# A change to a kernel

A Trainium2 kernel in Tile. Each change is traced through the code before it is run; then its result is given, and at the end why.

## The inputs

From the reference program:

~~~python
D_MODEL = 1024
BATCH = 1
SEQ = 512
DEPTH = 2
HEAD_DIM = 128
ROT_DIM = HEAD_DIM // 4
ROPE_THETA = 500000.0
DIL_PAIRS = ((128, 1), (512, 4), (2048, 16))
N_GROUPS = len(DIL_PAIRS)
A_HEADS = D_MODEL // HEAD_DIM
A_WIDTH = A_HEADS * HEAD_DIM
A_QKV = N_GROUPS * A_WIDTH
B_HEADS = D_MODEL // HEAD_DIM
B_KEY = 128
B_VAL = 128
B_WIDTH = B_HEADS * B_VAL
CHUNK = 64
MEM_LEN = 256
MEM_HEADS = 4
MEM_WIDTH = MEM_HEADS * HEAD_DIM
MIX_WIDTH = A_WIDTH + MEM_WIDTH
IN_A = 3 * A_QKV + MEM_WIDTH + MIX_WIDTH
IN_B = 3 * B_HEADS * B_KEY + MEM_WIDTH + MIX_WIDTH
N_A_LAYERS = (DEPTH + 1) // 2
N_B_LAYERS = DEPTH // 2
EPS = 1e-6
ATTN_SCALE = 1.0 / math.sqrt(HEAD_DIM)
GRID_W = 64
CTX_LEN = 256
HEAD_DIM_2 = 64
ROPE_BASE = 10000.0
NORM_EPS = 1e-6
NEG_INF = -1e30
Q_BLOCK = 128
DIFF_HEADS = 4
DIFF_WIDTH = DIFF_HEADS * 2 * HEAD_DIM_2
NA_HEADS = 8
NA_WIDTH = NA_HEADS * HEAD_DIM_2
NA_MAX_ROWS = 8
NA_COLS = 16
AB_Q_COLS = DIFF_WIDTH + NA_WIDTH
GQA_HEADS = 16
def setup_inputs(seed=0):
    out = dict(first_inputs(seed))
    for name, value in second_inputs(seed + 1).items():
        if name != "x":
            out[name + "_2"] = value
    return out
def setup_inputs(seed=0):
    import zlib
    import numpy as np
    out = dict(_drawn_inputs(seed))
    spreads = {}
    factors = {'q_gain_a': 8.0,
     'k_gain_a': 8.0,
     'mem_norm_gain': 8.0,
     'mem_q_gain': 8.0,
     'mem_k_gain': 8.0,
     'norm_g_2': 8.0,
     'diff_lambda_2': 23.491,
     'diff_sub_g_2': 31.535,
     'na_rpb_2': 8.0,
     'attn_sinks_2': 8.0,
     'final_g_2': 32.052}
    for name, (base, spread) in spreads.items():
        noise = np.random.default_rng([zlib.crc32(name.encode()), seed]).standard_normal(out[name].shape)
        drawn = base * np.exp(spread * noise) if base else spread * noise
        out[name] = jnp.asarray(drawn.astype(out[name].dtype))
    for name, factor in factors.items():
        out[name] = (out[name] * factor).astype(out[name].dtype)
    return out
~~~

## The kernel

This version passes the check below. Parts that the changes do not touch are left out, as marked.

~~~python
import heapq
import math
from contextlib import ExitStack
import numpy as np
import concourse.bass as bass
import concourse.tile as tile
from concourse import mybir
F32 = mybir.dt.float32
F32R = mybir.dt.float32r
I32 = mybir.dt.int32
U8 = mybir.dt.uint8
AF = mybir.ActivationFunctionType
ALU = mybir.AluOpType
AX = mybir.AxisListType
PSUM = bass.MemoryType.PSUM
DRAM = bass.MemoryType.DRAM
D = 1024
S = 512
NT = 4
KC = 8
EPS = 1e-6
NEG = -1e30
def _constants():
    p = np.arange(128)
    c = {}
    c["ident"] = np.eye(128)
    j = np.arange(256)
    dist = 128 + p[:, None] - j[None, :]
    c["mask0"] = np.where((dist >= 0) & (dist <= 128), 0.0, NEG)
    dd = p[:, None] - p[None, :]
    c["mask1"] = np.where(dd >= 0, 0.0, NEG)
    c["mask2"] = np.where((dd >= 0) & (dd % 4 == 0), 0.0, NEG)
    c["invf"] = np.tile((500000.0 ** (-np.arange(0, 32, 2, dtype=np.float32) / np.float32(32))).astype(np.float32), (128, 1))
    c["tri"] = (p[:, None] <= p[None, :]) * 1.0
    c["sfx"] = (p[:, None] > p[None, :]) * 1.0
    d = np.arange(128)
    rot = np.zeros((128, 128))
    lo = d[d % 32 < 16]
    rot[lo + 16, lo] = -1.0
    rot[lo, lo + 16] = 1.0
    c["rot"] = rot
    cols, off, parts = {}, 0, []
    for k, v in c.items():
        cols[k] = (off, v.shape[1])
        off += v.shape[1]
        parts.append(v.astype(np.float32))
    return np.concatenate(parts, axis=1), cols
CST, CCOL = _constants()
LEVELS = (64, 32, 16, 8, 4, 2, 1)
def _axial():
    t = np.arange(S)
    inv = np.float32(10000.0) ** (-np.arange(16, dtype=np.float32) / np.float32(16))
    ar = (t // 64).astype(np.float32)[:, None] * inv
    ac = (t % 64).astype(np.float32)[:, None] * inv
    ang = np.concatenate([ar, ar, ac, ac], axis=-1).astype(np.float32)
    cs = np.stack([np.cos(ang).T, np.sin(ang).T], axis=1).astype(np.float32)
    return np.ascontiguousarray(np.concatenate([cs, cs], axis=0)).reshape(128, 2 * S)
AXIAL = _axial()
BLO = (0, 0, 1, 2)
BHI = (2, 3, 4, 4)
BOFF = (0, 256, 640, 1024)
def _swa_mask():
    i = np.arange(128)[:, None]
    j = np.arange(384)[None, :]
    return np.where(np.abs(i - (j - 128)) <= 128, 0.0, NEG).astype(np.float32)
def _na_index():
    q = np.arange(128)
    out = []
    for i in (0, 1, 3):
        qc, qr = 16 * i + q // 8, q % 8
        k = np.arange(BLO[i] * 128, BHI[i] * 128)
        kc, kr = k // 8, k % 8
        st = np.clip(qc - 8, 0, 48)
        ok = (kc[None, :] >= st[:, None]) & (kc[None, :] < st[:, None] + 16)
        dr = kr[None, :] - qr[:, None] + 7
        dc = np.clip(kc[None, :] - qc[:, None] + 15, 0, 30)
        out.append(np.where(ok, dr * 31 + dc, 465))
    return np.concatenate(out, axis=1)
NA_INDEX = _na_index()
NA_OFF = (0, 256, 256, 640)
FPARTS = ((0, 6), (6, 12), (12, 18), (18, 22))
def _level_masks():
    s = np.arange(128)[:, None]
    t = np.arange(128)[None, :]
    m = [((s // (2 * b) == t // (2 * b)) & (s % (2 * b) < b))[:, np.arange(128) % (2 * b) >= b] for b in LEVELS] + [s == t]
    return np.concatenate(m, axis=1).astype(np.float32)
LMASK = _level_masks()
MANUAL = False
AHEAD = 2
WBUFS = (3, 3)
HOLD = 2
N4, N2 = 17, 21
DWAIT, DSTEP, BSTEP, BWAIT, INFLIGHT = 5.0, 2.5, 1.2, 4.0, 2
XWAIT = 2.7
KORD2 = (4, 5, 6, 7, 0, 1, 2, 3)
def _pieces(w, cols):
    k, n = w.shape[0], len(cols)
    kp = 1024 // n
    return np.ascontiguousarray(w[:, cols].reshape(k // 128 // kp, kp, 128, n).transpose(0, 2, 1, 3)).reshape(-1, 128, 1024)
def _chunks(w, *cols):
    return np.concatenate([_pieces(w, np.asarray(c)) for c in cols])
KORD = (8, 9, 10, 11, 0, 1, 2, 3, 4, 5, 6, 7)
def layout(inp):
    f = {k: np.asarray(v) for k, v in inp.items()}
    a = np.arange
    cat = np.concatenate
    o = {}
    o["cst"] = CST
    o["lmask"] = LMASK
    o["x"] = f["x"][0]
    o["mem"] = f["mem"][0]
    pos = f["positions"][0]
    o["pos"] = np.ascontiguousarray(cat([pos.reshape(4, 128).T, pos.reshape(128, 4)], axis=1))
    col = lambda g: g.reshape(-1, 8, 128).transpose(2, 0, 1)
    o["gcols"] = np.ascontiguousarray(cat([col(f["norm_gain"]), col(f["mem_norm_gain"]), col(f["norm_g_2"])], axis=1))
    wa = f["w_in_a"][0]
    cols = [a(9216, 9728)]
    for b in range(4):
        h = b * 256 + a(256)
        for g in range(3):
            cols.append(cat([g * 1024 + h, 3072 + g * 1024 + h]))
        cols.append(cat([6144 + 1024 + h, 6144 + 2048 + h]))
        cols.append(6144 + h)
    cols += [9728 + 1024 + a(512), 9728 + a(512), 9728 + 512 + a(512)]
    o["wA"] = _chunks(wa, *cols)
    rows = cat([k * 128 + a(128) for k in KORD])
    o["wOA"] = _chunks(f["w_out_a"][0][rows], a(512), 512 + a(512))
    o["wMKV"] = cat([_chunks(f["w_mem_kv"][l], a(512), 512 + a(512)) for l in range(2)])
    qk = np.stack([f["q_gain_a"][0], f["k_gain_a"][0]], axis=0)
    o["gA_row"] = np.ascontiguousarray(qk[:, :, 0:32]).reshape(1, 192)
    o["gA_col"] = np.ascontiguousarray(qk.reshape(6, 128).T)
    o["gM_col"] = np.ascontiguousarray(np.stack([f["mem_q_gain"], f["mem_k_gain"]], axis=1).reshape(4, 128).T)
    wb = f["w_in_b"][0]
    cols = []
    for b in range(4):
        h = b * 256 + a(256)
        cols += [cat([1024 + h, 2048 + h]), h]
    cols += [3072 + a(512), 3584 + 1024 + a(512), 3584 + a(512), 3584 + 512 + a(512)]
    o["wB"] = _chunks(wb, *cols)
    o["wOB"] = _chunks(f["w_out_b"][0][rows], a(512), 512 + a(512))
    o["lbl"] = np.ascontiguousarray(f["lb_logits"].reshape(2, 4, 256).transpose(1, 0, 2)).reshape(4, 512)
    o["gB_col"] = np.ascontiguousarray(f["o_gain_b"][0].reshape(128, 1))
    aw = f["ada_w_2"]
    o["wADA"] = np.ascontiguousarray(aw.reshape(2, 8, 128, 6, 1024).transpose(0, 3, 1, 2, 4)).reshape(96, 128, 1024)
    ab = f["ada_b_2"].reshape(2, 6, 4, 256)
    abp = np.zeros((2, 6, 4, 32, 256), np.float32)
    abp[:, :, :, 0:2] = ab[:, :, :, None]
    o["bADA"] = abp.reshape(12, 128, 256)
    cc = np.stack([f["c_2"][0], f["c_ctx_2"]], axis=0)
    o["cc"] = np.ascontiguousarray(cc.reshape(2, 8, 128).transpose(2, 1, 0)).reshape(128, 16)
    o["ctx"] = f["ctx_2"][0]
    o["axial"] = AXIAL
    o["swa"] = _swa_mask()
    o["final_g"] = f["final_g_2"].reshape(1, 1024)
    o["lam"] = f["diff_lambda_2"].reshape(1, 256)
    o["gS_col"] = np.ascontiguousarray(f["diff_sub_g_2"].reshape(128, 1))
    o["sinks"] = f["attn_sinks_2"].reshape(1, 16)
    rpb = f["na_rpb_2"][0].reshape(8, 465)
    rpb = cat([rpb, np.full((8, 1), NEG, np.float32)], axis=1)
    o["nab"] = np.ascontiguousarray(rpb[:, NA_INDEX])
    wab = f["w_in_ab_2"][0]
    cols = []
    for q0, k0, v0 in ((512, 2048, 2560), (0, 1024, 1536)):
        cols.append(v0 + a(512))
        for h in range(4):
            cols.append(cat([c + h * 128 + a(128) for c in (q0, k0)]))
    o["wAB"] = _chunks(wab, *cols)
    o["wOAB"] = _chunks(f["w_out_ab_2"][0].reshape(8, 128, 1024)[list(KORD2)].reshape(1024, 1024), a(512), 512 + a(512))
    row = []
    for gp in range(2):
        for hq in range(4):
            for g in (2 * gp, 2 * gp + 1):
                row.append((4 * g + hq) * 64 + a(64))
    row = cat(row)
    o["wC"] = _chunks(f["w_in_c_2"][0], 1024 + a(512), *row.reshape(8, 128))
    o["wOC"] = _chunks(f["w_out_c_2"][0][row], a(512), 512 + a(512))
    for l in range(2):
# ... lines 178 to 180 left out
        o[f"wG{l}"] = cat([_pieces(w2[p0 * 128:p1 * 128], ch * 512 + a(512)) for p0, p1 in FPARTS for ch in range(2)])
# ... lines 182 to 188 left out
class Builder:
# ... lines 190 to 207 left out
    def poll(self):
        go = True
        while go:
            go = False
            for w in list(self.waits):
                if w[0]():
                    self.waits.remove(w)
# ... lines 215 to 253 left out
    def mm3(self, out, sh, sl, mh, ml, start, stop):
        self.mm(out, sh, mh, start, False)
        self.mm(out, sh, ml, False, False)
        self.mm(out, sl, mh, False, stop)
# ... lines 258 to 327 left out
    def act(self, get, kc, p):
        self.until(lambda: get() is not None and kc in get().lo)
        return (get().hi if p == 0 else get().lo)[kc]
    def tok(self, get, t, done, c0=0, w=512, ncols=512, stat=None):
        stat = stat or self.nat
        return Bank([128, w], [(lambda pt: pt, lambda kc, kk, p, W: stat(self.act(get, kc, p), t),
                                lambda kc, kk, p, W: W[p][:, kk * ncols + c0:kk * ncols + c0 + w])], done)
    def tok2(self, get, t, done, c0=0, ncols=256):
        reg = [(lambda pt, a=a: pt[:, a], lambda kc, kk, p, W, a=a: self.nat(self.act(get, kc, p), t + a),
                lambda kc, kk, p, W: W[p][:, kk * ncols + c0:kk * ncols + c0 + 256]) for a in range(2)]
        return Bank([128, 2, 256], reg, done)
    def feat(self, get, c0, done, ncols=512):
        return Bank([128, S], [(lambda pt: pt, lambda kc, kk, p, W: W[p][:, kk * ncols + c0:kk * ncols + c0 + 128],
                                lambda kc, kk, p, W: self.act(get, kc, p))], done)
    def feat2(self, get, cs, done, ncols=256):
        reg = [(lambda pt, a=a: pt[:, a], lambda kc, kk, p, W, c=c: W[p][:, kk * ncols + c:kk * ncols + c + 128],
                lambda kc, kk, p, W: self.act(get, kc, p)) for a, c in enumerate(cs)]
# ... lines 345 to 362 left out
    def norm_new(self, nt, g, sh, where, outs):
        N = Split()
        N.nt, N.g, N.sh, N.where, N.outs = nt, g, sh, where, outs
        N.ss, N.xn, N.n = self.sm([128, nt, 2], f"nss{nt}"), {}, 0
        return N
    def norm_half(self, N, t, ch, xs):
        junk = self.s2([128, 512], name="junk")
        self.nc.scalar.activation(out=junk, in_=xs, func=AF.Square, accum_out=N.ss[:, t, ch:ch + 1])
    def norm_row(self, N, t, xh):
# ... lines 372 to 375 left out
        for ch in range(2):
            xn = self.s2([128, 512], name="xn")
            if ch == 0:
                nc.scalar.activation(out=xn, in_=xh[ch], func=AF.Copy, scale=r)
            else:
                nc.vector.tensor_scalar(out=xn, in0=xh[ch], scalar1=r, scalar2=None, op0=ALU.mult)
            N.xn[t, ch] = xn
# ... lines 383 to 427 left out
    def norm_load(self, srcs, first=False):
        nc = self.nc
        xs = []
        for t, src in enumerate(srcs):
# ... lines 432 to 435 left out
            else:
                x = [self.s2([128, 512], name="xin") for _ in range(2)]
                for ch in range(2):
                    nc.scalar.dma_start(out=x[ch], in_=src[:, ch * 512:(ch + 1) * 512])
            xs.append(x)
        return xs
    def norm_in(self, srcs, g, sh, where, xs=None):
        hT = Split()
        N = self.norm_new(len(srcs), g, sh, where, hT)
        xs = xs or self.norm_load(srcs)
        for t, x in enumerate(xs):
            for ch in range(2):
                self.norm_half(N, t, ch, x[ch])
# ... lines 449 to 470 left out
    def setup(self):
        nc = self.nc
        self.ada_i, self.mods, self.modc = 0, {}, {}
# ... lines 474 to 527 left out
    def ada_end(self, l, v, acc):
        nc = self.nc
        if v % 3 == 2:
            m = self.dram.tile([128, 256], F32, name=f"mod{l}{v}", tag=f"mod{l}{v}")
            nc.scalar.dma_start(out=m, in_=acc)
            self.mods[l, v] = m
# ... lines 534 to 544 left out
    def gate_row(self, l, r, v, ch):
        t = self.s2([128, 2, 256], name="gate")
        src = self.mods[l, v].rearrange("(j u) c -> j u c", u=32)[2 * ch:2 * ch + 2, r, :]
        self.nc.scalar.dma_start(out=t, in_=src.partition_broadcast(128))
        return t.rearrange("p a c -> p (a c)")
# ... lines 550 to 584 left out
        st = {"n": 0}
# ... lines 586 to 608 left out
        st = {}
# ... lines 610 to 686 left out
    def plan_out(self, name, norm, before):
        st = {"x": {}}
        def start(ch):
            if ch == 0:
# ... lines 691 to 698 left out
            return [self.tok(lambda: self.yT, t, lambda pt, t=t: done(ch, t, pt)) for t in range(NT)]
        def done(ch, t, pt):
            x, N = st["x"][t], st["N"]
            xs = x[:, ch * 512:(ch + 1) * 512]
            self.nc.vector.tensor_tensor(out=xs, in0=pt, in1=xs, op=ALU.add)
            if N is not None:
                self.norm_half(N, t, ch, xs)
            if ch == 1:
# ... lines 707 to 709 left out
        for ch in range(2):
            self.chunk(name, 6 * ch, 6, 2, lambda ch=ch: start(ch), hold=HOLD * ch)
# ... lines 712 to 756 left out
    def rotate(self, tk, gr, i):
        nc = self.nc
        T = self.CS[gr]
        sl = slice(2 * i, 2 * i + 2)
        ab = self.s2([128, 2, 2, 4, 32], name="rota")
        nc.gpsimd.tensor_tensor(out=ab[:, 0], in0=tk[:, :, :, 0:32], in1=T[:, 0, sl], op=ALU.mult)
        nc.gpsimd.tensor_tensor(out=ab[:, 1, :, :, 0:16], in0=tk[:, :, :, 16:32], in1=T[:, 1, sl, :, 0:16], op=ALU.mult)
        nc.gpsimd.tensor_tensor(out=ab[:, 1, :, :, 16:32], in0=tk[:, :, :, 0:16], in1=T[:, 1, sl, :, 16:32], op=ALU.mult)
        nc.gpsimd.tensor_tensor(out=tk[:, :, :, 0:32], in0=ab[:, 0], in1=ab[:, 1], op=ALU.add)
    def plan_a(self):
# ... lines 767 to 773 left out
        def later():
# ... lines 775 to 777 left out
            yield XWAIT
# ... lines 779 to 805 left out
    def plan_batch_a(self, b):
        nc = self.nc
        p0 = 4 + 18 * b
        st = {"P": {}, "V": {}, "sc": 0, "h": {}}
# ... lines 810 to 820 left out
        def qk(g):
# ... lines 822 to 831 left out
            for hh in range(2):
                qT, kT = T[hh], T[2 + hh]
                if g == 0:
                    P = self.s4([128, 4, 256], name="P0")
# ... lines 836 to 847 left out
                else:
                    if hh == 0:
                        st["PP", g] = self.s4([128, 2, 4, 128], name="P12")
                    P = st["PP", g][:, hh]
# ... lines 852 to 854 left out
                    for r in range(4):
                        sl = slice(r * 128, r * 128 + 128)
                        self.mm(ps[:, r, :], qT[:, sl], kT[:, sl], True, True)
# ... lines 858 to 886 left out
    def groups_a(self, b, st):
# ... lines 888 to 922 left out
        P = st["P"]
# ... lines 924 to 1010 left out
        st = {"f": [], "v": []}
# ... lines 1012 to 1033 left out
    def gla(self, b, st):
# ... lines 1035 to 1040 left out
        for i in range(2):
            f, sl = st["f"][i], slice(2 * i, 2 * i + 2)
            nc.scalar.activation(out=t1[:, sl], in_=f, func=AF.Abs)
            nc.vector.scalar_tensor_tensor(out=bb[:, sl], in0=f, scalar=0.0, in1=bc(lb, 2), op0=ALU.min, op1=ALU.add)
            nc.scalar.activation(out=t1[:, sl], in_=t1[:, sl], func=AF.Exp, scale=-1.0)
            nc.scalar.activation(out=t1[:, sl], in_=t1[:, sl], func=AF.Ln, bias=1.0)
            yield 1.0
        for i in range(2):
            f, sl = st["f"][i], slice(2 * i, 2 * i + 2)
            nc.vector.tensor_tensor(out=bb[:, sl], in0=bb[:, sl], in1=t1[:, sl], op=ALU.subtract)
            nc.vector.tensor_tensor(out=kk[:, sl], in0=bb[:, sl], in1=f, op=ALU.subtract)
            nc.gpsimd.tensor_tensor(out=t1[:, sl], in0=bb[:, sl], in1=bc(la, 2), op=ALU.subtract)
# ... lines 1053 to 1106 left out
        def score(n, p):
# ... lines 1108 to 1111 left out
            for h in range(2):
                for t in range(4):
                    sl = slice(t * 128, t * 128 + 128)
                    self.mm(ps[:, h, t], X[:, h, sl], w(X[:, h, sl]), True, True)
# ... lines 1116 to 1118 left out
        def diagonal():
            mk = self.lmask[:, 448:576].unsqueeze(1).to_broadcast([128, 4, 128])
            for h in range(2):
                ps = self.ps([128, 4, 128], "pA")
                for t in range(4):
                    sl = slice(t * 128, t * 128 + 128)
                    self.mm(ps[:, t, :], kT[:, h, sl], qT[:, h, sl], True, True)
# ... lines 1126 to 1256 left out
    def diff_job(self, h, U, Kc, Kx, Vc, Vx, nt, dst, end, turn=None):
# ... lines 1258 to 1262 left out
        st = {"n": 0}
        nb = 2 if Kx is None else 6
        def fin(t, P):
# ... lines 1266 to 1281 left out
        for t in range(nt):
            ts = slice(t * 128, t * 128 + 128)
            P = [(self.s4 if nb == 6 else self.s2)([128, nb * 128], name="dP") for _ in range(2)]
# ... lines 1285 to 1311 left out
            self.spawn(self.after(DWAIT, fin(t, P[0])))
# ... lines 1313 to 1323 left out
    def plain_pair(self, U, K, V, c0, dst, end):
        nc = self.nc
        for a in range(2):
            P = self.s2([128, 2, 256], name="cP")
# ... lines 1328 to 1354 left out
    def band_pair(self, U, Kc, Kx, Vc, Vx, vcol, bias, sink, dst, view, end, turn, small=False):
        nc = self.nc
        N = [(BHI[i] - BLO[i]) * 128 for i in range(4)]
# ... lines 1358 to 1362 left out
        st = {"n": 0}
        def head(a):
# ... lines 1365 to 1370 left out
            for ip in range(2):
                sl = slice(2 * ip, 2 * ip + 2)
# ... lines 1373 to 1376 left out
                nc.vector.tensor_reduce(out=m[:, 0, sl], in_=psc, op=ALU.max, axis=AX.X)
# ... lines 1378 to 1383 left out
                nc.vector.tensor_tensor(out=m[:, 0, sl], in0=m[:, 0, sl], in1=m[:, 1, sl], op=ALU.max)
                if sink is not None:
                    nc.vector.tensor_scalar(out=m[:, 0, sl], in0=m[:, 0, sl], scalar1=sink[a], scalar2=-1.0,
                                            op0=ALU.max, op1=ALU.mult)
                else:
                    nc.vector.tensor_scalar(out=m[:, 0, sl], in0=m[:, 0, sl], scalar1=-1.0, scalar2=None, op0=ALU.mult)
# ... lines 1390 to 1463 left out
        st = {"V": {}, "n": 0}
# ... lines 1465 to 1576 left out
        st = {}
# ... lines 1578 to 1598 left out
            nc.sync.dma_start(out=st["sk"], in_=self.I["sinks"][0].partition_broadcast(128))
            def donek(gp, pt):
                k = yield from self.rope(pt)
                K = st["K"][gp]
                self.stack_k(k, [(K[a][:, 0], K[a][:, 1]) for a in range(2)])
            def donev(t, pt):
                if t == 0:
                    st["Vx"] = self.s4([128, 4, 256], name="Vx")
                nc.scalar.activation(out=st["Vx"][:, t:t + 2], in_=pt, func=AF.Copy)
            return ([self.feat(lambda: self.hT, 128 * gp, lambda pt, gp=gp: self.spawn(donek(gp, pt))) for gp in range(2)] +
                    [self.tok2(lambda: self.hT, t, lambda pt, t=t: donev(t, pt), c0=256, ncols=512) for t in (0, 2)])
        def queries(p):
            gp, hq = p // 4, p % 4
            def start():
                self.until(lambda: self.att_turn >= 2 * p - 2)
                return [self.feat(lambda: self.hT, 0, lambda pt: self.spawn(doneq(pt)), ncols=128)]
            def doneq(pt):
                q = yield from self.rope(pt)
                U = self.s4([128, 2, S], F32R, name="U")
                Ul = [U[:, 0], U[:, 1]]
                self.stack_q(q, Ul, 0.125)
                yield 3.0
                K, Kc, sk = st["K"][gp], st["Kc"][gp], st["sk"]
                def bias(a, i):
                    o = 128 if i == 0 else 0
                    return st["swa"][:, o:o + (BHI[i] - BLO[i]) * 128]
                def dst():
                    self.y[p] = self.hp.tile([128, S], F32, tag=f"c{p}", name="y")
                    return self.y[p]
                hd = [4 * (2 * gp + a) + hq for a in range(2)]
                yield from self.band_pair(Ul, [(Kc[:, a, 0], Kc[:, a, 1]) for a in range(2)],
                                          [(K[a][:, 0], K[a][:, 1]) for a in range(2)], lambda j: st["Vc"][:, j],
                                          lambda j: st["Vx"][:, j], lambda a: (2 * gp + a) * 64, bias,
                                          [sk[:, d:d + 1] for d in hd], dst, lambda z: z,
                                          lambda: self.ydone.add(("x", p)), 2 * p, small=True)
            self.chunk("wC", 4 + p, 1, 8, start)
        self.call(begin)
        self.chunk("wC", 0, 4, 2, ctx_kv)
        self.chunk("wC", 0, 4, 2, x_kv)
        for p in range(8):
            queries(p)
        self.plan_out2(1)
        self.call(self.dump2("c1m"))
        if self.stop == "c1m":
            return
        self.plan_ffn(1)
        self.call(self.dump2("c1"))
    def plan_out2(self, l):
        order = KORD2 if l == 0 else range(8)
        def split():
            nc = self.nc
            for pos, kc in enumerate(order):
                yield lambda: ("x", kc) in self.ydone and (l == 1 or ("c", kc) in self.ydone)
                for S_, y, n in ((self.yT, self.y, S), (self.yTc, self.yc if l == 0 else None, 256)):
                    if y is None:
                        continue
                    hl = (self.s4 if n == S else self.s2)([128, 2, n], F32R, name="yT")
                    nc.scalar.activation(out=hl[:, 0], in_=y[kc], func=AF.Copy)
                    nc.vector.tensor_tensor(out=hl[:, 1], in0=y[kc], in1=hl[:, 0].bitcast(F32), op=ALU.subtract)
                    S_.hi[pos], S_.lo[pos] = hl[:, 0], hl[:, 1]
                yield 0.2
        def load():
            yield lambda: len(self.yT.lo) == 8
            for t in ([4, 5] if l == 0 else []) + list(range(4)):
                x = self.s4([128, D], name="x")
                self.nc.scalar.dma_start(out=x, in_=self.xd[t] if t < 4 else self.I["ctx"][(t - 4) * 128:(t - 3) * 128, :])
                self.rows[t] = x
        def begin():
            self.yT, self.yTc, self.rows = Split(), Split(), {}
            self.spawn(split())
            self.spawn(load())
        self.call(begin)
        def norm():
            self.nhT, self.nhTc = Split(), Split()
            g, s = self.modc[l, 4], self.modc[l, 3]
            N = {"x": self.norm_new(NT, g[:, 0], s[:, 0], self.x_places(), self.nhT)}
            if l == 0:
                N["c"] = self.norm_new(2, g[:, 1], s[:, 1], self.c_places(), self.nhTc)
            return N
        self.out2(f"wO{'AB' if l == 0 else 'C'}", 0, 4, l, 2, lambda: self.yT, lambda: self.yTc, norm)
    def out2(self, name, p0, n, l, v, get, getc, norm, final=False):
        nc = self.nc
        st = {}
        def start(ch, which):
            if ch == 0 and which != "c":
                st["N"] = norm() if norm is not None else None
            if which != "c":
                st["g"] = None
            bs = []
            if which != "c":
                bs = [self.tok(get, t, lambda pt, t=t: done(ch, t, pt)) for t in range(4)]
            if which != "x" and l == 0:
                bs = [self.tok(getc, t, lambda pt, t=t: done(ch, 4 + t, pt)) for t in range(2)] + bs
            return bs
        def done(ch, t, pt):
            sl = slice(ch * 512, ch * 512 + 512)
            self.until(lambda: t in self.rows)
            if st["g"] is None:
                st["g"] = [self.gate_row(l, r, v, ch) for r in range(2 if l == 0 else 1)]
            xs = self.rows[t][:, sl]
            tm = self.s2([128, 512], name="gt")
            nc.vector.tensor_tensor(out=tm, in0=pt, in1=st["g"][t // 4], op=ALU.mult)
            e = nc.vector if (ch == 1 and norm is not None) else nc.gpsimd
            e.tensor_tensor(out=xs, in0=xs, in1=tm, op=ALU.add)
            if norm is None:
                return
            N = st["N"]["x" if t < 4 else "c"]
# ... lines 1706 to 1712 stand in the diff
                        nc.scalar.dma_start(out=self.xd[t], in_=self.rows[t])
        for ch in range(2):
            for which in (("x", "c") if l == 0 and v == 2 and ch == 0 else ("xc",)):
                self.chunk(name, p0 + n * ch, n, 2, lambda ch=ch, which=which: start(ch, which),
                           hold=min(HOLD, n) if ch and norm is not None else 0)
    def final(self, N, t):
        nc = self.nc
        s = self.sm([128, 1], "nsum")
        nc.gpsimd.tensor_tensor(out=s, in0=N.ss[:, t, 0:1], in1=N.ss[:, t, 1:2], op=ALU.add)
        r = self.rstd(s, 1, D, "nrm")
        for ch in range(2):
# ... lines 1724 to 1730 stand in the diff
        def begin():
            self.hT, self.hTc = self.nhT, self.nhTc
        self.call(begin)
        def hidden(blk, st, k):
            w = {}
            def start():
                if k == 0:
                    st["u"], st["uc"] = Split(), Split()
                bs = [self.feat(lambda: self.hT, 0, done1, ncols=256), self.feat(lambda: self.hT, 128, done3, ncols=256)]
                if both:
                    bs = [self.feat2(lambda: self.hTc, (0, 128), donec)] + bs
                return bs
            def done1(pt):
                w["sg"] = self.s2([128, S], name="sg")
                nc.scalar.activation(out=w["sg"], in_=pt, func=AF.Silu)
            def split(ut, out, n):
                hl = (self.s4 if n == S else self.s2)([128, 2, n], F32R, name="u")
                nc.scalar.activation(out=hl[:, 0], in_=ut, func=AF.Copy)
                nc.vector.tensor_tensor(out=hl[:, 1], in0=ut, in1=hl[:, 0].bitcast(F32), op=ALU.subtract)
                out.hi[k], out.lo[k] = hl[:, 0], hl[:, 1]
            def done3(pt):
                ut = self.s2([128, S], name="ut")
                nc.vector.tensor_tensor(out=ut, in0=pt, in1=w["sg"], op=ALU.mult)
                split(ut, st["u"], S)
            def donec(pt):
                sg = self.s2([128, 2, 256], name="sgc")
                nc.scalar.activation(out=sg[:, 0], in_=pt[:, 0], func=AF.Silu)
                nc.vector.tensor_tensor(out=sg[:, 1], in0=pt[:, 1], in1=sg[:, 0], op=ALU.mult)
                split(sg[:, 1], st["uc"], 256)
            self.chunk(f"wF{l}", 2 * blk, 2, 4, start)
        def norm():
            if l == 0:
                self.nhT, self.nhTc = Split(), Split()
                g, s = self.modc[1, 1], self.modc[1, 0]
                self.xd = [self.dram.tile([128, D], F32, name=f"xe{t}", tag=f"xe{t}") for t in range(NT)]
                return {"x": self.norm_new(NT, g[:, 0], s[:, 0], self.x_places(), self.nhT),
                        "c": self.norm_new(2, g[:, 1], s[:, 1], self.c_places(), self.nhTc)}
            N = self.norm_new(NT, None, None, None, None)
            N.row = self.row(self.I["final_g"][0], name="FG")
            return {"x": N}
        p = 0
        for part, (b0, b1) in enumerate(FPARTS):
            st = {}
            for blk in range(b0, b1):
                hidden(blk, st, blk - b0)
            n = (b1 - b0) // 2
            last = part == len(FPARTS) - 1
            self.out2(f"wG{l}", p, n, l, 5, lambda st=st: st["u"], lambda st=st: st["uc"], norm if last else None,
                      final=last and l == 1)
            p += 2 * n
    def dump2(self, stop):
        def fn():
            if self.stop == stop:
                self.drain()
                for t in self.rows:
                    self.nc.sync.dma_start(out=self.out[t * 128:(t + 1) * 128, :], in_=self.rows[t])
        return fn
def build(tc, I, out, stop=None):
    Builder(tc, I, out, stop).run()
def kernel(**inputs):
    import concourse.bacc as bacc
    from concourse.bass_utils import run_bass_kernel_spmd
    arrays = layout(inputs)
    nc = bacc.Bacc("TRN2", target_bir_lowering=False, num_devices=1)
    aps = {k: nc.dram_tensor(f"in_{k}", v.shape, mybir.dt.from_np(v.dtype), kind="ExternalInput").ap()
           for k, v in arrays.items()}
    out = nc.dram_tensor("out_x", (S, D), F32, kind="ExternalOutput").ap()
    with tile.TileContext(nc) as tc:
        build(tc, aps, out)
    r = run_bass_kernel_spmd(nc, [{f"in_{k}": v for k, v in arrays.items()}], core_ids=[0])
    return r.results[0]["out_x"].reshape(1, S, D)
~~~

## The check

Each version is built for the chip and then run in the instruction-level simulator with its race detector on. The run must end, and the outputs must be finite and agree with the reference within bounds. A version can fail by a data race, a semaphore race, a deadlock, NaN or inf, wrong values, a read of memory that it has not written, or a refusal by the build. The simulator fills memory that was never written with NaN and refuses most reads of bytes that still belong to an earlier tile. Tile gives a tile its slot at its first write; tiles of one tag take their slots in the order in which the code first writes them, while other ready work may be reordered; a deadlock over slots is found when the kernel is built.

## Change 1, to the kernel above

~~~diff
--- before.py
+++ after.py
@@ -1706,7 +1706,10 @@
             self.norm_half(N, t % 4, ch, xs)
             if ch == 1:
                 if final:
-                    self.final(N, t)
+                    st["fin"] = st.get("fin", []) + [t]
+                    for u in st["fin"][:-1] if t < 3 else st["fin"]:
+                        self.final(N, u)
+                        st["fin"].remove(u)
                 else:
                     self.norm_row(N, t % 4, [self.rows[t][:, 0:512], self.rows[t][:, 512:]])
                     if v == 5 and t < 4:
@@ -1724,7 +1727,8 @@
             sl = slice(ch * 512, ch * 512 + 512)
             o = self.s2([128, 512], name="fin")
             nc.vector.scalar_tensor_tensor(out=o, in0=self.rows[t][:, sl], scalar=r, in1=N.row[:, sl], op0=ALU.mult, op1=ALU.mult)
-            nc.sync.dma_start(out=self.out[t * 128:(t + 1) * 128, sl], in_=o)
+            e = nc.sync if ch == 0 else nc.scalar
+            e.dma_start(out=self.out[t * 128:(t + 1) * 128, sl], in_=o)
     def plan_ffn(self, l):
         nc = self.nc
         both = l == 0
~~~

### Trace

1. The diff, hunk by hunk.
   - Hunk 1, in `done` of `out2`: the direct `self.final(N, t)` becomes a list `st["fin"]` of pending row tiles, drained by a `for` loop that calls `self.final(N, u)` and removes `u`. It touches `self.rows[u]`, `N.ss[:, u]`, tag `nsum`, tile `fin`, and output rows `u*128:(u+1)*128`.
   - Hunk 2, in `final`: the output DMA of half `ch == 1` moves from the sync queue to the scalar queue. Source is `o`, [128, 512] F32 in SBUF. Destination is `self.out[..., 512:1024]`.

2. Who reaches the changed branch? `final=last and l == 1`, so only the last part of `plan_ffn(1)`. There `l == 0` is false, so `which` is `"xc"`, and `start` returns `[self.tok(get, t, ...) for t in range(4)]`. With `ch == 1` the branch is entered once for each t in 0, 1, 2, 3. `st` is the local dictionary of that one `out2` call, so the list starts absent and `st.get("fin", [])` gives `[]`.

3. How does the `for` line parse? The conditional covers the whole iterable: `(st["fin"][:-1] if t < 3 else st["fin"])`. For t < 3 the slice is a fresh list, so removal in the body cannot disturb the iteration. For t = 3 the iterable is the very list that `remove` edits.

4. By hand, banks finishing in listed order.
   - t = 0: fin = [0]; slice [] ; no call.
   - t = 1: fin = [0, 1]; slice [0]; `final(N, 0)`; fin = [1].
   - t = 2: fin = [1, 2]; slice [1]; `final(N, 1)`; fin = [2].
   - t = 3: fin = [2, 3]; iteration is over the list itself. Index 0 gives u = 2, `final(N, 2)`, then `remove(2)` leaves [3]. The iterator advances to index 1, the length is 1, and the loop ends. `final(N, 3)` is never called.

5. Could another line write tile 3 of the output? The printed writers of `self.out` are `final` and `dump2`. `dump2` writes only if `self.stop == stop`; `kernel` calls `build(tc, aps, out)` with `stop=None`, and the name there is `"c1"`, so it stays silent. The `else` arm with `norm_row` is not taken when `final` is true. No printed code revisits `st["fin"]` after the last bank. Lines of the builder are left out, but nothing shown drains this list.

6. Would a different order of bank completion rescue it? The machinery that calls `done` is left out. If t = 3 came before the others, the later trips with t < 3 slice off their own last entry, so that tile would stay pending. If t = 3 comes last with two pending, the second is skipped. Only a list of length one at t = 3 empties fully, and then no other tile may come afterwards; with four tiles that does not arise, since the preceding t < 3 always leaves its own entry. Some 128-row block is therefore missing in every order.

7. Consequence: in listed order, output rows 384 to 511, 128 × 1024 F32, receive no DMA. Memory that was never written is filled with NaN, and these bytes are in the returned output. No instruction reads them, so no refused read occurs inside the kernel; the NaN appears when the outputs are checked for finiteness.

8. Is the delay of `final` itself unsafe? `final(N, 0)` now runs after t = 1 has updated `rows[1]` and `N.ss[:, 1, 1]`. It reads `rows[0]` and `N.ss[:, 0, 0:2]`, whose writers (`e.tensor_tensor` and `norm_half(N, 0, ch, xs)`) were issued earlier. The per-tile columns are distinct, and Tile tracks the read after write. `N.row` is set in `norm`, at ch 0.

9. Is the scalar DMA legal? The Trainium skill's DMA page states that a plain copy may be issued from SP or ACT, both HWDGE. `o` is SBUF, F32 to F32 with no cast. The halves 0:512 and 512:1024 are disjoint, so their completion order does not matter. The wait from the vector write of `o` to the DMA, and from the DMA to reuse of its `s2` slot, come from tile tracking. This hunk closes.

10. Could something fail before the end? Shapes and tags are unchanged, and fewer tiles are requested than before. `rows[3]` merely has its last reader earlier, at `norm_half`. No added wait can form a cycle. The ranking is thus a single certain fault: an output block left unwritten, forecast to be met as NaN in the output, ahead of a finite mismatch that would need the buffer to start at a finite value.

Verdict before the run: it produces NaN or inf (chance of passing: 2 in 100).

### Result

The version produced NaN or inf.

~~~text
output 0 (1, 512, 1024): relative error nan (under 2e-2 is asked for); farthest at (0, 384, 0): nan for -0.4227367639541626; 131072 of 524288 elements are not finite
~~~

## Trying a fix

Step 4 found this fault: at t = 3 the loop iterates the list that `remove` edits, so `final(N, 3)` is skipped. The message agrees: the farthest element is at row 384, and 131072 elements are 128 × 1024, rows 384 to 511. The repair iterates over a copy.

~~~diff
--- before.py
+++ after.py
@@ -1708,5 +1708,5 @@
                 if final:
                     st["fin"] = st.get("fin", []) + [t]
-                    for u in st["fin"][:-1] if t < 3 else st["fin"]:
+                    for u in st["fin"][:-1] if t < 3 else list(st["fin"]):
                         self.final(N, u)
                         st["fin"].remove(u)
~~~

With a copy, t = 3 calls `final` for 2 and then 3, so all four row tiles are written while the delay and the scalar-queue DMA stay. The new work is one more `final` with two `fin` tiles, the same total as before the change. The remaining risk is a completion order in which t = 3 is not last, which would leave a tile pending, but the missing block of exactly rows 384 to 511 fits the listed order. Chance of passing: 96 in 100.

The patched version passed the check.

The run confirms that draining a copy at t = 3 writes the whole output; the patched version was not run on a chip. The patch cures the fault and gives up neither the delayed `final` nor the scalar-queue DMA, though no run tested either hunk alone. It still relies on t = 3 coming last: in any other order one tile would stay pending.

## Why change 1 failed

The rule is Python's own: a `for` loop over a list keeps an index, so removing the current entry inside the body moves the next one into the index already passed. A slice is a fresh list and is safe. Before the change, `self.final(N, t)` ran directly in each trip, with no list to drain. A chip would be harmed too: no instruction stores the skipped rows, so they would hold whatever the buffer held (not run).

The trace in hindsight. The forecast was right. Step 4 decided it, and step 5 ruled out another writer. Step 6 could not read the order in which banks finish, since that code is left out, but its conclusion does not depend on it. If t = 3 comes last, tile 3 is skipped. If a t < 3 comes last, first or middle place for t = 3 alike, that last tile stays pending. The missing rows 384 to 511 fit t = 3 coming last. Step 5 noted left-out lines as well; the NaN result settles that none of them writes the block. The deferred calls that step 8 closed and the scalar-queue store that step 9 closed both remain in the patched version, which passed the check.

To carry over. When a change defers per-tile work through a list, run the final drain by hand: a loop that iterates a list and removes the current entry from that same list skips the entry after it, if there is one, so count that every output block still gets its store.
